# A change to a kernel

A Trainium2 kernel in Tile for eight cores. Each change is traced through the code before it is run; then its result is given, and at the end why.

## The inputs

From the reference program:

~~~python
D_MODEL = 1024
BATCH = 1
SEQ = 1024
DEPTH = 1
HEAD_DIM = 64
NSA_HEADS = 8
NSA_GROUPS = 2
NSA_REP = NSA_HEADS // NSA_GROUPS
CMP_BLOCK = 32
CMP_STRIDE = 16
CMP_HIDDEN = 256
SEL_BLOCK = 64
SEL_TOPK = 16
NSA_WINDOW = 512
NSA_QBLOCK = 128
SWA_HEADS = 8
SWA_KV_HEADS = 2
SWA_REP = SWA_HEADS // SWA_KV_HEADS
SWA_WINDOW = 128
SWA_QBLOCK = 128
D_FF = 4 * D_MODEL
NUM_BUCKETS = 32
MAX_DISTANCE = 1024
N_BIAS_HEADS = NSA_HEADS + SWA_HEADS
RMS_EPS = 1e-6
NSA_Q_DIM = NSA_HEADS * HEAD_DIM
NSA_KV_DIM = NSA_GROUPS * HEAD_DIM
SWA_Q_DIM = SWA_HEADS * HEAD_DIM
SWA_KV_DIM = SWA_KV_HEADS * HEAD_DIM
IN_SIZES = (NSA_Q_DIM,) + (NSA_KV_DIM,) * 6 + (3 * NSA_HEADS, SWA_Q_DIM, SWA_KV_DIM, SWA_KV_DIM, D_MODEL, D_MODEL)
IN_DIM = int(sum(IN_SIZES))
IN_OFFSETS = tuple(int(o) for o in np.cumsum(IN_SIZES)[:-1])
kernel_name = 'hybrid_nsa_swa_sink_gated_block'
_drawn_inputs = setup_float32
def setup_float32(seed: int = 0) -> dict:
    key = jax.random.key(0)
    ks = jax.random.split(key, 20)
    nrm = lambda k, shape, scale: jax.random.normal(k, shape, jnp.float32) * scale
    gain = lambda k: 1.0 + nrm(k, (DEPTH, D_MODEL), 0.05)
    cin = CMP_BLOCK * HEAD_DIM
    return {
        'x': nrm(ks[0], (BATCH, SEQ, D_MODEL), 1.0),
        'norm_mix_pre': gain(ks[1]),
        'norm_mix_post': gain(ks[2]),
        'norm_mlp_pre': gain(ks[3]),
        'norm_mlp_post': gain(ks[4]),
        'w_in': nrm(ks[5], (DEPTH, D_MODEL, IN_DIM), D_MODEL ** -0.5),
        'cmp_pos_k': nrm(ks[6], (DEPTH, CMP_BLOCK, HEAD_DIM), 0.5),
        'cmp_w1_k': nrm(ks[7], (DEPTH, cin, CMP_HIDDEN), cin ** -0.5),
        'cmp_w2_k': nrm(ks[8], (DEPTH, CMP_HIDDEN, HEAD_DIM), CMP_HIDDEN ** -0.5),
        'cmp_pos_v': nrm(ks[9], (DEPTH, CMP_BLOCK, HEAD_DIM), 0.5),
        'cmp_w1_v': nrm(ks[10], (DEPTH, cin, CMP_HIDDEN), cin ** -0.5),
        'cmp_w2_v': nrm(ks[11], (DEPTH, CMP_HIDDEN, HEAD_DIM), CMP_HIDDEN ** -0.5),
        'attn_sinks': nrm(ks[12], (DEPTH, SWA_HEADS), 0.5),
        'rel_bias': nrm(ks[13], (NUM_BUCKETS, N_BIAS_HEADS), 0.5),
        'w_up_nsa': nrm(ks[14], (DEPTH, NSA_Q_DIM, D_MODEL), NSA_Q_DIM ** -0.5),
        'w_up_swa': nrm(ks[15], (DEPTH, SWA_Q_DIM, D_MODEL), SWA_Q_DIM ** -0.5),
        'w_out': nrm(ks[16], (DEPTH, D_MODEL, D_MODEL), D_MODEL ** -0.5),
        'w_mlp_in': nrm(ks[17], (DEPTH, D_MODEL, D_FF), D_MODEL ** -0.5),
        'w_mlp_out': nrm(ks[18], (DEPTH, D_FF, D_MODEL), D_FF ** -0.5),
    }
def setup_float32(seed=0):
    import zlib
    import numpy as np
    out = dict(_drawn_inputs(seed))
    spreads = {}
    factors = {'attn_sinks': 8.0}
    for name, (base, spread) in spreads.items():
        noise = np.random.default_rng([zlib.crc32(name.encode()), seed]).standard_normal(out[name].shape)
        drawn = base * np.exp(spread * noise) if base else spread * noise
        out[name] = jnp.asarray(drawn.astype(out[name].dtype))
    for name, factor in factors.items():
        out[name] = (out[name] * factor).astype(out[name].dtype)
    return out
def setup_inputs():
    return {k: jnp.asarray(v).astype(jnp.bfloat16) for k, v in setup_float32(0).items()}
~~~

## The kernel

This version passes the check below. Parts that the changes do not touch are left out, as marked.

~~~python
import ml_dtypes
import numpy as np
from contextlib import ExitStack
import concourse.bass as bass
from concourse import mybir
from concourse.libnrt import (
    TRN2_NUM_CORES_PER_NODE,
    PhysicalAddress,
    get_dma_mask_from_physical,
    logical_to_physical_core_id,
)
BF = mybir.dt.bfloat16
F32 = mybir.dt.float32
ACT = mybir.ActivationFunctionType
ALU = mybir.AluOpType
AX = mybir.AxisListType
GROUPS = [list(range(8))]
EPS = 1e-6
MASKED = -1e30
DEN_MIN, DEN_MAX, BIAS_MAX = 1e-12, 1e20, 40.0
ALL_IN_RANGE = 128 * 32 + 32 * 16
GUARD_ENGINES = (mybir.EngineType.PE, mybir.EngineType.Activation, mybir.EngineType.DVE)
BRANCHES = ("win", "swa", "cmp", "slc")
OFF_Q, OFF_KV, OFF_GN, OFF_QS, OFF_GA, OFF_GB = 0, 512, 1280, 1304, 2072, 3096
BUCKET_STARTS = list(range(16)) + [16, 21, 27, 35, 46, 59, 77, 99, 128, 166, 216, 280, 363, 470, 609, 790]
def input_shard_spec():
    return {
        "x": (None, ("core_a", "core_b", "hbm"), None),
        "w_up_nsa": (None, None, "hbm"),
        "w_up_swa": (None, None, "hbm"),
        "w_out": (None, "hbm", None),
        "w_mlp_in": (None, None, "hbm"),
        "w_mlp_out": (None, "hbm", None),
    }
def bucket(d):
    return int(np.searchsorted(np.asarray(BUCKET_STARTS), d, side="right") - 1)
# ... lines 37 to 53 left out
def cmp_mask():
    n = np.arange(64)[:, None]
    i = np.arange(514)[None, :]
    return ((i >= 8 * n + 16) & (n < 63)).astype(ml_dtypes.bfloat16)
def bcast(ap, n):
    return ap.unsqueeze(len(ap.shape)).to_broadcast(list(ap.shape) + [n])
def core_of_rank(arm, rank):
    logical = arm.logical - arm.logical % 8 + rank
    return logical_to_physical_core_id(logical % TRN2_NUM_CORES_PER_NODE, arm.node_id_4 & 1, trn_type="TRN2")
def kernel(tc, ins, outs):
# ... lines 64 to 66 left out
    w_in_k = ins["w_in"][0].rearrange("(k p) c -> p k c", p=128)
    pid = nc.partition_id()
    rep = pid // 2
    half = pid % 2
# ... lines 71 to 78 left out
    with es:
# ... lines 80 to 85 left out
        dp = es.enter_context(tc.tile_pool(name="dp", bufs=1, space=bass.MemoryType.DRAM))
        e1 = ExitStack()
        bank = [e1.enter_context(tc.tile_pool(name="pbank", bufs=8, space=bass.MemoryType.PSUM))]
        def bank_tile(shape, dtype, name):
            return bank[0].tile(shape, dtype, name=name, tag="bank")
        def after(d, e):
            tc.add_manual_dep(d.ins, e.ins.name, mybir.DependencyInfo(mybir.DependencyClass.Sync, mybir.DependencyReason.DATA),
                              reason="keep the DMA queues short")
        class Exchange:
            def __init__(self, outs, sems):
                self.outs = [o[:] for o in outs]
                self.cm = tc.collective(replica_groups=GROUPS, shared_outs=self.outs, sems=sems)
                self.cc = self.cm.__enter__()
                self.free = list(self.cc.sems)
            def close(self):
                self.cm.__exit__(None, None, None)
            def gather(self, dst, src):
                sem = self.free.pop(0)
                inc = self.cc.remote_dma_broadcast_einops(dst, src, remote_sem=sem, repeat="R p f -> S p R f")
                self.cc.wait_inc(sem, inc, acquire=[dst])
            def scatter(self, dst, src):
                sem = self.free.pop(0)
                inc = self.cc.remote_dma_broadcast_einops(dst, src, remote_sem=sem, rearrange="R p S f -> S p R f")
                self.cc.wait_inc(sem, inc, acquire=[dst])
            def tell_entered(self, token):
                sem = self.free.pop(0)
                told = self.cc.remote_sem_update_broadcast(sem).ins
                self.told = (sem, told.remote_sem_inc(), token)
            def wait_entered(self):
                sem, inc, token = self.told
                self.cc.wait_inc(sem, inc, acquire=[token[:]])
            def swap_with_partner(self, dst, src):
                sem = self.free.pop(0)
                engines = set()
                for arm in tc.SwitchCoreId([mybir.EngineType.Pool], n=128):
                    me, peer = arm.pa.phys, core_of_rank(arm, arm.logical % 8 ^ 1)
                    mask = get_dma_mask_from_physical(me, peer)
                    to = PhysicalAddress.from_phys(peer)
                    self.cc.remote_dma(dst, src, remote_sem=sem, pid=to.pnc, routing_id=to.rid, dma_engine_mask=mask)
                    engines.add(bin(mask).count("1"))
                assert len(engines) == 1, engines
                self.cc.wait_inc(sem, engines.pop(), acquire=[dst])
            def send_to_rank0(self, dsts, srcs):
                def mask(arm, rank):
                    return get_dma_mask_from_physical(core_of_rank(arm, rank), core_of_rank(arm, 0))
# ... lines 131 to 141 left out
        u_all = cp.tile([128, 2, 8, 128], BF, name="u_all")
        uo, up_ = u_all[:, 0], u_all[:, 1]
        kvA = al.tile([128, 8, 520], BF, name="kvA")
        kvB = al.tile([128, 8, 520], BF, name="kvB")
        qr = al.tile([128, 8, 128], BF, name="qr")
        hr = al.tile([128, 8, 70], F32, name="hr")
        hT = al.tile([128, 8, 64], BF, name="hT")
        orT = cp.tile([128, 8, 256], BF, name="orT")
        first = Exchange([up_, kvA, kvB, qr, hr, hT, orT], 7)
        xt = cp.tile([128, 1024], BF, name="xt")
# ... lines 152 to 154 left out
        ident = cp.tile([128, 128], BF, name="ident")
        g_.dma_start(out=ident[:], in_=c_ident[:, :])
        gpre = al.tile([8, 128], BF, name="gpre")
        gpre2 = al.tile([8, 128], BF, name="gpre2")
        sy.dma_start(out=gpre[:], in_=ins["norm_mix_pre"][0].rearrange("(k p) -> k p", p=128))
        oh = al.tile([33, 2, 896], BF, name="oh")
        sy.dma_start(out=oh[:], in_=c_oh[bass.ds(half, 1)].rearrange("o b h c -> b (o h) c"))
        tab = al.tile([33, 16], BF, name="tab")
        v.memset(tab[32:33], MASKED)
        g_.dma_start(out=tab[0:32], in_=ins["rel_bias"][:, :])
        wA, wB = (al.tile([128, 8, 256], BF, name=nm) for nm in ("wA", "wB"))
        wQ = al.tile([128, 8, 512], BF, name="wQ")
# ... lines 167 to 170 left out
        wgn = al.tile([128, 8, 24], BF, name="wgn")
        later.append(sy.dma_start(out=wgn[:], in_=w_in_k[:, :, OFF_GN:OFF_GN + 24]))
        w1 = al.tile([128, 2, 2, 2, 256], BF, name="w1")
        pos = al.tile([32, 2, 2, 64], BF, name="pos")
        w2 = al.tile([128, 2, 2, 64], BF, name="w2")
        misc = al.tile([128, 644], BF, name="misc")
        flip, mask = misc[:, 0:128], misc[0:64, 128:642]
        later.append(sy.dma_start(out=misc[:], in_=c_misc[:, :]))
        def w1_dmas():
            for ty, nm in enumerate(("k", "v")):
                w1d = ins["cmp_w1_" + nm][0].rearrange("(m o d) h -> d m o h", m=4, d=64)
                for g in range(2):
                    sy.dma_start(out=w1[64 * g:64 * g + 64, ty].rearrange("d a i h -> d (a i) h").unsqueeze(2), in_=w1d[:, :, bass.ds(pid, 1), :])
        sinks = al.tile([128, 8], BF, name="sinks")
        lkv = [al.tile([128, 520], BF, name=f"lkv{i}") for i in range(2)]
        for loc in lkv:
            g_.memset(loc[:, 256:520], 1.0)
        hb = al.tile([128, 8, 70], F32, name="hb")
        g_.memset(hb[:, :, 63], 0.0)
        vc = al.tile([64, 132], BF, name="vc")
        g_.memset(vc[:], 1.0)
        qz = [[al.tile([128, 4, 2, 64], BF, name=f"q{i}{g}") for g in range(2)] for i in range(2)]
# ... lines 193 to 195 left out
        epst = cp.tile([128, 2], F32, name="epst")
        v.memset(epst[:, 0:1], EPS)
        v.memset(epst[:, 1:2], 4 * EPS)
        warm = cp.tile([128, 1], F32, name="warm")
        s.activation(warm[:], epst[:, 0:1], ACT.Sqrt)
        def rstd_of(ssq, scale, name, eps):
            r = cp.tile([128, 1], F32, name=name)
            s.activation(r[:], ssq[:], ACT.Sqrt, bias=eps, scale=scale)
            ri = cp.tile([128, 1], F32, name=name + "i")
            v.reciprocal(ri[:], r[:])
            return ri
        def square_sum(src, name):
            sq = cp.tile([128, 2], F32, name=name + "2")
            s.activation(junk[:, 0:512], src[:, 0:512], ACT.Square, accum_out=sq[:, 0:1])
            v.scalar_tensor_tensor(junk[:, 512:1024], src[:, 512:1024], 1.0, src[:, 512:1024], op0=ALU.mult, op1=ALU.mult, accum_out=sq[:, 1:2])
            sm = cp.tile([128, 1], F32, name=name)
            v.tensor_tensor(sm[:], sq[:, 0:1], sq[:, 1:2], op=ALU.add)
            return sm
        def scaled_rows(dst, src, r):
            v.tensor_scalar(dst[:, 0:640], src[:, 0:640], r[:], None, op0=ALU.mult)
            s.activation(dst[:, 640:1024], src[:, 640:1024], ACT.Copy, scale=r[:])
        def transposed_scaled(src, gcol, dst, cut=5):
            tps = []
            for lo, hi in ((0, cut), (cut, 8)):
                tp = bank_tile([128, 5, 128], BF, "tp")
                for k in range(lo, hi):
                    t.transpose(tp[:, k - lo, :], src[:, k * 128:(k + 1) * 128], ident[:])
                tps.append(tp)
            d = v.tensor_tensor(dst[:, 0:cut], tps[0][:, 0:cut], bcast(gT[:, gcol:gcol + cut], 128), op=ALU.mult)
            for k in range(cut, 8):
                s.activation(dst[:, k], tps[1][:, k - cut], ACT.Copy, scale=gT[:, gcol + k:gcol + k + 1])
            return d
        zero = cp.tile([128, 512], BF, name="zero")
        v.memset(zero[:], 0.0)
        def keep_warm(n):
            for _ in range(n):
                ps = bank_tile([128, 512], F32, "idle")
                t.matmul(ps[:], zero[:, 0:128], zero[:], start=True, stop=True)
        keep_warm(11)
        junk = cp.tile([128, 1024], BF, name="junk")
        rs0 = rstd_of(square_sum(xt, "ss"), 1.0 / 1024, "rs0", epst[:, 0:1])
        gT = cp.tile([128, 16], F32, name="gT")
        etm = al.tile([33, 4], BF, name="etm")
        v.tensor_copy(out=etm[:].unsqueeze(2), in_=tab[:].rearrange("b (a r) -> b a r", r=4)[:, :, bass.ds(rep, 1)])
        fps = []
        for hk in range(2):
# ... lines 242 to 244 left out
            t.matmul(fy[:, 192:384], etm[:, 2:4], oh[:, hk, 704:896], start=True, stop=True)
            fps.append((fx, fy))
        gp_ps = bank_tile([128, 16], BF, "gp_ps")
        t.transpose(gp_ps[:, 0:8], gpre[0:8, :], ident[0:8, 0:8])
        un = cp.tile([128, 1024], BF, name="un")
# ... lines 250 to 255 left out
        g_.dma_start(out=gpre2[:], in_=ins["norm_mlp_pre"][0].rearrange("(k p) -> k p", p=128))
        for ty, nm in enumerate(("k", "v")):
            g_.dma_start(out=pos[:, ty, 0, :], in_=ins["cmp_pos_" + nm][0])
            g_.dma_start(out=w2[:, ty], in_=ins["cmp_w2_" + nm][0].rearrange("(h p) d -> p h d", p=128))
        g_.dma_start(out=sinks[:], in_=ins["attn_sinks"][0].unsqueeze(0).to_broadcast([128, 8]))
        uu = (uo, up_)
        fsb = al.tile([2, 2, 896], BF, name="fsb")
# ... lines 263 to 266 left out
        fd = dp.tile([2, 2, 896], BF, name="fd")
        sy.dma_start(out=fd[:], in_=fsb[:])
        fda = fd[:]
        hank = al.tile([128, 2, 832], BF, name="hank")
        w1_dmas()
        for hk in range(2):
            skew = bass.AP(tensor=fda.tensor, offset=fda.offset + hk * 896, ap=[[1, 64], [1792, 2], [1, 832]])
            sy.dma_start(out=hank[64 * (1 - hk):64 * (1 - hk) + 64], in_=skew)
        sel = al.tile([128, 2, 8], BF, name="sel")
        for i in range(2):
            v.tensor_copy(out=sel[:, i].unsqueeze(2), in_=ident[:].rearrange("p (m c) -> p m c", c=8)[:, bass.ds(half * 8, 8), bass.ds(rep + 4 * i, 1)])
        s.activation(warm[:], epst[:, 0:1], ACT.Exp)
        def kv_banks():
            return [bank_tile([128, 2, 128], F32, "kvp") for _ in range(2)]
        def kv_matmuls(ps, w, q):
            for k in range(8):
                t.matmul(ps[0][:, q], w[:, k, 0:128], uu[q][:, k, :], start=(k == 0 and q == 0), stop=(k == 7), skip_group_check=True)
            for k in range(8):
                t.matmul(ps[1][:, q], uu[q][:, k, :], w[:, k, 128:256], start=(k == 0 and q == 0), stop=(k == 7), skip_group_check=True)
        def kv_out(ps, i, every):
            loc = lkv[i]
            s.activation(loc[:, 0:256].rearrange("p (t c) -> p t c", t=2), ps[0][:], ACT.Copy)
            d = v.tensor_copy(out=loc[:, 256:520].rearrange("p (t c) -> p t c", t=2)[:, :, 2:130], in_=ps[1][:])
            first.gather(every[:], loc[:])
            return d
        def q_matmuls(q):
            for k4 in range(2):
                for r in range(4):
                    wr = wQ[:].rearrange("p k (g r d) -> p k g r d", g=2, r=4)[:, :, :, r, :]
                    for k in range(4 * k4, 4 * k4 + 4):
                        for g in range(2):
                            t.matmul(qp[r % 2][64 * g:64 * g + 64, r // 2, q, :], wr[:, k, g], uu[q][:, k, :],
                                     start=(k == 0 and q == 0 and r < 2), stop=(k == 7), skip_group_check=True)
        psA = kv_banks()
        kv_matmuls(psA, wA, 0)
        pos_ps = bank_tile([128, 2, 32], BF, "pos_ps")
        def positions():
            for ty in range(2):
                v.tensor_copy(out=pos[:, ty, 1], in_=pos[:, ty, 0])
                t.transpose(pos_ps[:, ty], pos[:, ty].rearrange("o g d -> o (g d)"), ident[0:32, 0:32])
            posT = al.tile([128, 2, 32], F32, name="posT")
            v.tensor_copy(out=posT[:], in_=pos_ps[:])
            posc = al.tile([128, 2, 2, 2], F32, name="posc")
            v.tensor_copy(out=posc[:].rearrange("p y a i -> p y (a i)").unsqueeze(3), in_=posT[:].rearrange("p y (m o) -> p y m o", m=4)[:, :, :, bass.ds(pid, 1)])
            return posc
        qp = [bank_tile([128, 2, 2, 128], F32, "qp") for _ in range(2)]
        q_matmuls(0)
        kv_matmuls(psA, wA, 1)
        kv_out(psA, 0, kvA)
        qsrc = al.tile([128, 4, 2, 2, 64], BF, name="qsrc")
        q_matmuls(1)
        for r in range(4):
            src = qp[r % 2][:, r // 2].rearrange("p q (h j) -> p h q j", h=2)
            if r % 2 == 0:
                v.tensor_copy(out=qsrc[:, r], in_=src)
            else:
                s.activation(qsrc[:, r], src, ACT.Copy)
        first.scatter(qr[:], qsrc[:].rearrange("p r h q j -> p (r h) (q j)"))
        posc = positions()
        psB = kv_banks()
        for q in range(2):
            kv_matmuls(psB, wB, q)
        lastB = kv_out(psB, 1, kvB)
        def key_tile(hi, kt):
            return 2 * (kt // 2) + hi, (kt % 2) ^ hi
        def k_of(kvx, hi, kt):
            r, q = key_tile(hi, kt)
            return kvx[:, r, 128 * q:128 * q + 128]
        def v_of(kvx, hi, kt, g):
            r, q = key_tile(hi, kt)
            o = 256 + 132 * q + 1 + 65 * g
            return kvx[:, r, o:o + 65]
# ... lines 339 to 345 left out
        ebs = al.tile([128, 2, 512], BF, name="ebs")
        ebn = al.tile([128, 2, 320], BF, name="ebn")
        ebw = al.tile([128, 2, 128], BF, name="ebw")
# ... lines 349 to 356 left out
        gnt = al.tile([24, 2, 2, 64], BF, name="gnt")
        s.activation(gnt[:], gnp[:].rearrange("p q (h j) -> p h q j", h=2), ACT.Tanh, scale=0.5)
        def gates_for_heads():
            gtp = pac.tile([128, 2, 24], BF, name="gtp", tag="acc")
            for h in range(2):
                t.transpose(gtp[:, h, :], gnt[:, h].rearrange("p q j -> p (q j)"), ident[0:24, 0:24])
            for h in range(2):
                for g in range(2):
                    v.tensor_copy(out=hb[:, :, 64:70].rearrange("p (r h) (g b) -> p h g r b", h=2, g=2)[:, h, g],
                                  in_=gtp[:, h, :].rearrange("p (g r b) -> p g r b", g=2, r=4)[:, g])
        floor = al.tile([128, 4, 2, 4], F32, name="floor")
        g_.memset(floor[:], DEN_MIN)
        g_.tensor_scalar(floor[:, 2, :, 0], misc[:, 642:644][:, bass.ds(half, 1)].to_broadcast([128, 2]), -DEN_MIN, DEN_MIN, op0=ALU.mult, op1=ALU.add)
        ones = al.tile([128, 1], BF, name="ones")
        g_.memset(ones[:], 1.0)
        tok = al.tile([32, 16], BF, name="tok")
        tok2 = al.tile([32, 16], BF, name="tok2")
        tcnt = al.tile([32, 1], F32, name="tcnt")
        tcntb = al.tile([32, 1], BF, name="tcntb")
        def check_biases():
            v.tensor_scalar(tok[:], tab[0:32], BIAS_MAX, None, op0=ALU.is_le)
            v.scalar_tensor_tensor(tok2[:], tab[0:32], -BIAS_MAX, tok[:], op0=ALU.is_ge, op1=ALU.mult, accum_out=tcnt[:])
            v.tensor_copy(out=tcntb[:], in_=tcnt[:])
        dens = al.tile([128, 4, 2, 4], F32, name="dens")
        keep_warm(5)
        esink = al.tile([128, 8], F32, name="esink")
        s.activation(esink[:], sinks[:], ACT.Exp)
        qT = [[q[:].rearrange("p k q j -> p (k q j)") for q in qs] for qs in qz]
        def queries(i):
            q4 = qr[:].rearrange("p (k i) (q j) -> p k i q j", i=2, q=2)[:, :, i]
            for g in range(2):
                q = qz[i][g]
                p0 = slice(64 * g, 64 * g + 64)
                if i == 0:
                    v.tensor_copy(out=q[p0], in_=q4[p0])
                else:
                    for tl in range(2):
                        s.activation(q[p0, :, tl, :], q4[p0, :, 1 - tl, :], ACT.Copy)
        queries(0)
        xc = al.tile([128, 2, 2, 64], BF, name="xc")
        xp = al.tile([128, 2, 2, 2, 64], BF, name="xp")
        def compress_inputs():
            kca = kvA[:].rearrange("p (k i) f -> p k i f", i=2)[:, :, 0, 0:256].rearrange("p k (q m c) -> p k q m c", q=2, c=8)
            for i in range(2):
                for q in range(2):
                    v.tensor_copy(out=xc[:, 0, i].rearrange("p (k q n) -> p k q n", k=4, q=2)[:, :, q].unsqueeze(3),
                                  in_=kca[:, :, q, bass.ds(half * 8, 8), bass.ds(rep + 4 * i, 1)])
            vsel = psm.tile([128, 8, 2, 8], F32, name="vsel", tag="sm")
            for tt in range(8):
                r, q = key_tile(0, tt)
                t.matmul(vsel[:, tt].rearrange("p i n -> p (i n)"), kvA[:, r, 256 + 132 * q + 2:256 + 132 * q + 130],
                         sel[:].rearrange("p i n -> p (i n)"), start=(tt == 0), stop=True, skip_group_check=True)
            v.tensor_copy(out=xc[:, 1].rearrange("p i (t n) -> p t i n", t=8), in_=vsel[:])
            for ab in range(2):
                v.tensor_tensor(xp[:, ab].rearrange("p y i n -> p y i n")[:, :, :, 0:63], xc[:, :, :, ab:63 + ab], bcast(posc[:, :, ab], 63), op=ALU.add)
        def hidden_partials():
            hp = [psm.tile([128, 2, 2, 64], F32, name="hp", tag="sm") for g in range(2)]
            for ty in range(2):
                for ht in range(2):
                    for ab in range(2):
                        for i in range(2):
                            for g in range(2):
                                t.matmul(hp[g][:, ht, ty, 0:63], w1[64 * g:64 * g + 64, ty, ab, i, 128 * ht:128 * ht + 128],
                                         xp[64 * g:64 * g + 64, ab, ty, i, 0:63],
                                         start=(i == 0 and ht == 0 and ty == 0 and ab == 0), stop=(ab == 1 and i == 1), skip_group_check=True)
            for g in range(2):
                dst = hb[:, :, 0:63].rearrange("p (h y g) n -> p g h y n", y=2, g=2)[:, g]
                (s.copy if g else v.tensor_copy)(out=dst, in_=hp[g][:, :, :, 0:63])
            first.scatter(hr[:], hb[:])
        def hidden_gelu():
            h4 = al.tile([128, 4, 64], F32, name="h4")
            g_.tensor_tensor(h4[:], hr[:, 0:4, 0:64], hr[:, 4:8, 0:64], op=ALU.add)
            h2 = al.tile([128, 2, 64], F32, name="h2")
            g_.tensor_tensor(h2[:], h4[:, 0:2], h4[:, 2:4], op=ALU.add)
            hx = al.tile([128, 64], F32, name="hx")
            g_.tensor_tensor(hx[:], h2[:, 0], h2[:, 1], op=ALU.add)
            hq = al.tile([128, 64], F32, name="hq")
            g_.tensor_tensor(hq[:], hx[:], hx[:], op=ALU.mult)
            g_.tensor_scalar(hq[:], hq[:], 0.044715, 1.0, op0=ALU.mult, op1=ALU.add)
            g_.tensor_tensor(hq[:], hq[:], hx[:], op=ALU.mult)
            return hx, hq
        def hidden_out(hx, hq):
            ht_ = al.tile([128, 64], F32, name="ht_")
            s.activation(ht_[:], hq[:], ACT.Tanh, scale=0.7978845608028654)
            g_.tensor_scalar(ht_[:], ht_[:], 0.5, 0.5, op0=ALU.mult, op1=ALU.add)
            hg = al.tile([128, 64], BF, name="hg")
            g_.tensor_tensor(hg[:], ht_[:], hx[:], op=ALU.mult)
            first.gather(hT[:], hg[:])
        kcT = al.tile([128, 64], BF, name="kcT")
        def compressed_kv():
            kvc = pmm.tile([128, 2, 512], F32, name="kvc", tag="mm")
            for g in range(2):
                for ht in range(2):
                    t.matmul(kvc[64 * g:64 * g + 64, 0, 0:64], w2[:, 0, ht, :], hT[:, 4 * ht + g, :], start=(ht == 0), stop=(ht == 1), skip_group_check=True)
            for g in range(2):
                for ht in range(2):
                    t.matmul(kvc[0:64, 1, 64 * g:64 * g + 64], hT[:, 4 * ht + 2 + g, :], w2[:, 1, ht, :], start=(ht == 0 and g == 0), stop=(ht == 1), skip_group_check=True)
            v.tensor_copy(out=kcT[:], in_=kvc[:, 0, 0:64])
            v.tensor_copy(out=vc[:, 2:130], in_=kvc[0:64, 1, 0:128])
        bulk = []
        def load(dst, src, dep=None):
            d = sy.dma_start(out=dst, in_=src)
            for e in ([bulk[-2]] if len(bulk) >= 2 else []) + ([dep] if dep is not None else []):
                after(d, e)
            bulk.append(d)
        wG = [wp.tile([128, 8, 512], BF, name=f"wG{i}") for i in range(2)]
        for ab, o in ((1, OFF_GB), (0, OFF_GA)):
            for i in range(2):
                load(wG[ab][:, 4 * i:4 * i + 4], w_in_k[:, 4 * i:4 * i + 4, bass.ds(half * 512 + o, 512)], dep=lastB)
        wup = [None, None]
        for ab, nm in ((1, "w_up_swa"), (0, "w_up_nsa")):
            wt = wp.tile([128, 4, 512], BF, name=nm)
            wv = ins[nm][0].rearrange("(g r d) c -> g d r c", g=2, r=4)
            for g in range(2):
                load(wt[64 * g:64 * g + 64], wv[g])
            wup[ab] = wt
        wout = wp.tile([128, 4, 1024], BF, name="wout")
        wov = ins["w_out"][0].rearrange("(k p) c -> p k c", p=128)
        for i in range(2):
            load(wout[:, 2 * i:2 * i + 2], wov[:, 2 * i:2 * i + 2])
        gB = []
        for nm in ("norm_mix_post", "norm_mlp_post"):
            gb = wp.tile([128, 1024], BF, name="gB" + nm)
            load(gb[:], ins[nm][0].unsqueeze(0).to_broadcast([128, 1024]))
            gB.append(gb)
        w1v = ins["w_mlp_in"][0].rearrange("(k p) c -> p k c", p=128)
        w2v = ins["w_mlp_out"][0].rearrange("(k p) c -> p k c", p=128)
        wm1 = [wp.tile([128, 8, 512], BF, name=f"wm1_{i}") for i in range(4)]
        def load_wm1(pieces, dep=None):
            for n in pieces:
                i, k = n // 2, n % 2
                load(wm1[i][:, 4 * k:4 * k + 4], w1v[:, 4 * k:4 * k + 4, 512 * i:512 * i + 512], dep=dep)
        load_wm1(range(3))
        e1.close()
        e2 = ExitStack()
        pmm = e2.enter_context(tc.tile_pool(name="pmm", bufs=2, space=bass.MemoryType.PSUM, reuse_waits="tile"))
        pac = e2.enter_context(tc.tile_pool(name="pac", bufs=1, space=bass.MemoryType.PSUM, reuse_waits="tile"))
        psm = e2.enter_context(tc.tile_pool(name="psm", bufs=2, space=bass.MemoryType.PSUM, reuse_waits="tile"))
        gsel = al.tile([128, 3, 2, 4], F32, name="gsel")
        esel = al.tile([128, 2], F32, name="esel")
        def gate_values():
            for b in range(3):
                v.tensor_scalar(gsel[:, b], hr[:, :, 64:70].rearrange("p (k i) (g b) -> p g k i b", i=2, b=3)[:, :, :, 0, b], 0.5, 0.5, op0=ALU.mult, op1=ALU.add)
            v.tensor_copy(out=esel[:].unsqueeze(2), in_=esink[:].rearrange("p (g r) -> p g r", g=2)[:, :, bass.ds(rep, 1)])
        class Branch:
            def __init__(self, nm, gate, sink=False):
                self.nm, self.gate, self.sink = nm, gate, sink
                self.acc = None
                self.o = al.tile([128, 4, 2, 64], BF, name="o" + nm)
                self.den = dens[:, BRANCHES.index(nm)]
            def sums(self, sink_term=None):
                base = self.acc[:]
                dn = bass.AP(tensor=base.tensor, offset=base.offset, ap=[base.ap[0], [577, 2], [66, 4]])
                if self.sink:
                    v.tensor_tensor(self.den, dn, bcast(esel[:], 4) if sink_term is None else sink_term, op=ALU.add)
                else:
                    v.tensor_scalar(self.den, dn, 1e-30, None, op0=ALU.max)
            def normalize(self, cf=None):
                a4 = self.acc[:, :, 0:264].rearrange("p g (q c) -> p g q c", c=66)[:, :, :, 1:65]
                if cf is None:
                    cf = ap_.tile([128, 2, 4], F32, name="cf")[:]
                    v.reciprocal(cf, self.den)
                    if self.gate is not None:
                        v.tensor_tensor(cf, cf, gsel[:, self.gate], op=ALU.mult)
                v.tensor_tensor(self.o[:].rearrange("p q g d -> p g q d"), a4, bcast(cf, 64), op=ALU.mult)
            def finish(self):
                self.sums()
                self.normalize()
        class Step:
            rows = 128
            def __init__(self, br, kvx, hi, q, eb, bias, width, kts):
                self.br, self.kvx, self.hi, self.q, self.eb, self.bias = br, kvx, hi, q, eb, bias
                self.parts, off = [], 0
                for kt in kts:
                    j0, j1 = 64 * kt, min(512, 64 * kt + width)
                    self.parts.append((kt, j0, j1, off))
                    off += j1 - j0
                self.n = off
                self.first = kts[0] == 0
                self.last = kts[-1] == 7
            def scores(self):
                self.st = pmm.tile([128, 2, 512], F32, name="st", tag="mm")
                for kt, j0, j1, off in self.parts:
                    for g in range(2):
                        t.matmul(self.st[:, g, off:off + j1 - j0], k_of(self.kvx, self.hi, kt), self.q[g][:, j0:j1], start=True, stop=True)
            def full_scores(self, less=None):
                self.st = pmm.tile([128, 2, 512], F32, name="st", tag="mm")
# ... lines 544 to 556 left out
            def max_into(self, mx):
                for kt, j0, j1, off in self.parts:
                    w = mx[:, :, j0:j1]
                    v.tensor_tensor(w, w, self.st[:, :, off:off + j1 - j0], op=ALU.max)
            def full_exp(self):
                self.pt = ap_.tile([128, 2, 512], BF, name="pt")
                s.activation(self.pt[:, :, 0:self.n], self.st[:, :, 0:self.n], ACT.Exp, scale=0.125)
            def exp(self):
                n = self.n
                self.pt = ap_.tile([128, 2, 512], BF, name="pt")
                s.activation(self.pt[:, :, 0:n], self.st[:, :, 0:n], ACT.Exp, scale=0.125)
                for kt, j0, j1, off in self.parts:
                    w = self.pt[:, :, off:off + j1 - j0]
                    v.tensor_tensor(w, w, self.eb[:, :, 0:j1 - j0], op=ALU.mult)
            def products(self):
                if self.first:
                    self.br.acc = pac.tile([128, 2, 512], F32, name="acc", tag="acc")
                pieces = [(g, qt, kt, off - j0, max(j0, 128 * qt), min(j1, 128 * qt + 128))
                          for kt, j0, j1, off in self.parts for g in range(2) for qt in range(4)]
                pieces = sorted((p for p in pieces if p[4] < p[5]), key=lambda p: p[4] - p[5])
                for g, qt, kt, o, a, b in pieces:
                    t.matmul(self.br.acc[a - 128 * qt:b - 128 * qt, g, 66 * qt + g:66 * qt + g + 65], self.pt[:, g, o + a:o + b],
                             v_of(self.kvx, self.hi, kt, g), start=(kt == 0 and qt == 0), stop=(kt == 7), skip_group_check=True)
        pc = al.tile([64, 2, 512], BF, name="pc")
        class CmpStep:
            last = True
            rows = 64
            def __init__(self, br, q):
                self.br, self.q = br, q
            def scores(self):
                self.st = pmm.tile([64, 2, 512], F32, name="stc", tag="mm")
                for g in range(2):
                    t.matmul(self.st[:, g, :], kcT[:], self.q[g], start=True, stop=True)
            def full_scores(self, less=None):
                self.st = pmm.tile([64, 2, 512], F32, name="stc", tag="mm")
                for g in range(2):
                    t.matmul(self.st[:, g, :], kcT[:], self.q[g], start=True, stop=True, skip_group_check=True)
                    t.matmul(self.st[:, g, :], ident[0:64, 0:64], away[:], start=False, stop=True, skip_group_check=True)
                    if less is not None:
                        for qt in range(4):
                            t.matmul(self.st[:, g, 128 * qt:128 * qt + 128], less[:, g, qt, 0:64], ident[:], start=False, stop=True, skip_group_check=True)
            def max_into(self, mx):
                v.tensor_tensor(mx[0:64], mx[0:64], self.st[:], op=ALU.max)
            def full_exp(self):
                self.pt = pc
                s.activation(self.pt[:], self.st[:], ACT.Exp, scale=0.125)
            def exp(self):
                self.pt = pc
                for g in range(2):
                    s.activation(self.pt[:, g], self.st[:, g], ACT.Exp, scale=0.125)
                    v.tensor_tensor(self.pt[:, g, :], self.pt[:, g, :], mask[:, bass.ds(half, 512)], op=ALU.mult)
            def products(self):
                self.br.acc = pmm.tile([128, 2, 512], F32, name="accc", tag="mm")
                for g in range(2):
                    for qt in range(4):
                        t.matmul(self.br.acc[:, g, 66 * qt + g:66 * qt + g + 65], self.pt[:, g, 128 * qt:128 * qt + 128], vc[:, 1 + 65 * g:66 + 65 * g],
                                 start=(qt == 0), stop=True, skip_group_check=True)
        def evacuate(ps, w, k4, engine_copy):
            engine_copy(out=oS[:, k4, 0, w].rearrange("p k q j -> p k (q j)"), in_=ps)
        def for_odd_cores(w):
            for q in range(2):
                v.tensor_copy(out=oS[:, :, 1, w, q, :], in_=oS[:, :, 0, w, 1 - q, :])
        def transposed(dst, qts, os_, first_, last):
            for i, o in enumerate(os_):
                for n, qt in enumerate(qts):
                    t.matmul(dst[:, n, :], o[:, qt].rearrange("p g d -> p (g d)"), ident[:], start=(first_ and i == 0 and n == 0),
                             stop=(last and i == len(os_) - 1), skip_group_check=True)
        def swa_out():
            ps = pmm.tile([128, 4, 128], F32, name="ops", tag="mm")
            transposed(ps, range(4), [swa.o], True, True)
            evacuate(ps[:], 0, slice(0, 4), v.tensor_copy)
            for_odd_cores(0)
        def nsa_banks():
            return pmm.tile([128, 2, 128], F32, name="opsa", tag="mm"), pac.tile([128, 2, 128], F32, name="opsb", tag="acc")
        def nsa_transposed(ps, os_, first_, last):
            for h in range(2):
                transposed(ps[h], (2 * h, 2 * h + 1), os_, first_, last)
        def nsa_out(ps, second_copy):
            evacuate(ps[0][:], 1, slice(0, 2), v.tensor_copy)
            evacuate(ps[1][:], 1, slice(2, 4), second_copy)
            for_odd_cores(1)
        def guarded_softmax(br, steps):
# ... lines 639 to 644 left out
            row = ap_.tile([128, 2, 4], F32, name="row")
            for g in range(2):
                tp = psm.tile([128, 4, 128], BF, name="tpx", tag="sm")
# ... lines 648 to 653 left out
            some = ap_.tile([128, 2, 4], F32, name="some")
            v.tensor_scalar(some[:], row[:], MASKED, None, op0=ALU.is_gt)
            neg = ap_.tile([128, 2, 4], BF, name="neg")
# ... lines 657 to 664 left out
            if br.sink:
                sk = ap_.tile([128, 2, 4], F32, name="sk")
# ... lines 667 to 676 left out
        gts = [cp.tile([128, 4, 256], BF, name=f"gt{ab}") for ab in range(2)]
        def gate_work(chunks):
            if True:
                for ab, c2 in chunks:
                    gp = psm.tile([128, 2, 256], F32, name="gp", tag="sm")
                    for ct in range(2):
                        for k in range(8):
                            c = 2 * c2 + ct
                            t.matmul(gp[:, ct, :].rearrange("p (q j) -> p q j", q=2), wG[ab][:, k, 128 * c:128 * c + 128], u_all[:, :, k, :],
                                     start=(k == 0 and ct == 0), stop=(k == 7), skip_group_check=True)
                            if k % 2 == 1:
                                if True:
                                    if (ct, k) == (1, 7):
                                        ready.append((gts[ab][:, 2 * c2:2 * c2 + 2], gp))
                                    yield
        filler = gate_work(((1, 0), (1, 1), (0, 0)))
        ready = []
        def gate_tanh():
            while ready:
                dst, gp = ready.pop()
                s.activation(dst, gp[:], ACT.Tanh, scale=0.5)
        def fill(n):
            for _ in range(n):
                next(filler, None)
        oS = al.tile([128, 4, 2, 2, 2, 64], BF, name="oS")
        hcell = []
        idle_ps = []
        def idle(n):
            if not idle_ps:
                idle_ps.append(psm.tile([128, 512], F32, name="idle", tag="sm"))
            for _ in range(n):
                t.matmul(idle_ps[0][:], zero[:, 0:128], zero[:], start=True, stop=True)
        hooks = {
            0: lambda: (compress_inputs(), gates_for_heads(), idle(1)),
            1: lambda: (idle(6), hidden_partials()),
            2: lambda: (queries(1), check_biases()),
            4: lambda: (hcell.extend(hidden_gelu()), gate_values()),
            5: lambda: hidden_out(*hcell),
            10: compressed_kv,
        }
        steps[0].scores()
        for i, st in enumerate(steps):
            if i + 1 < len(steps):
                steps[i + 1].scores()
            st.exp()
            gate_tanh()
            if i in hooks:
                hooks[i]()
            if i:
                steps[i - 1].products()
                if steps[i - 1].last and steps[i - 1].br is not slc:
                    steps[i - 1].br.finish()
            if i >= 1 and st is not steps[-1]:
                fill(2 if i < 8 else 1)
            if i == 8:
                swa_out()
        steps[-1].products()
        slc.sums()
        cmpr.sums()
        rc = ap_.tile([128, 2, 2, 4], F32, name="rc")
        v.reciprocal(rc[:], dens[:, 2:4])
        fine = al.tile([128, 32], F32, name="fine")
        cnt = al.tile([128, 1], F32, name="cnt")
        cntb = al.tile([128, 1], BF, name="cntb")
# ... lines 741 to 744 left out
        slc.normalize(rc[:, 1])
        v.tensor_copy(out=cntb[:], in_=cnt[:])
        cmpr.normalize(rc[:, 0])
        fill(6)
        total = psm.tile([1, 1], F32, name="total", tag="sm")
        t.matmul(total[:], cntb[:], ones[:], start=True, stop=False)
        t.matmul(total[:], tcntb[:], ones[0:32], start=False, stop=True)
        count = al.tile([1, 1], mybir.dt.int32, name="count")
        v.tensor_copy(out=count[:], in_=total[:])
        ops = nsa_banks()
        nsa_transposed(ops, [win.o, slc.o], True, False)
        gate_tanh()
        nsa_transposed(ops, [cmpr.o], False, True)
        nsa_out(ops, s.copy)
        in_range = nc.values_load(count[0:1, 0:1], engines=GUARD_ENGINES)
        def last_gates():
            for _ in gate_work(((0, 1),)):
                pass
            gate_tanh()
        with tc.If(in_range == ALL_IN_RANGE, preferred_fallthrough_block=True) as safe:
            last_gates()
            ps = psm.tile([128, 512], F32, name="idle", tag="sm")
            for _ in range(7):
                t.matmul(ps[:], zero[:, 0:128], zero[:], start=True, stop=True)
        with safe.Else():
            last_gates()
            v.tensor_scalar(hank[:], hank[:], 8.0, None, op0=ALU.mult)
            away = al.tile([64, 512], BF, name="away")
            v.tensor_scalar(away[:], mask[:, bass.ds(half, 512)], 1.0, -8 * MASKED, op0=ALU.subtract, op1=ALU.mult)
            sink8 = al.tile([128, 2], F32, name="sink8")
            v.tensor_scalar(sink8[:].unsqueeze(2), sinks[:].rearrange("p (g r) -> p g r", g=2)[:, :, bass.ds(rep, 1)], 8.0, None, op0=ALU.mult)
            for br in (win, swa, slc, cmpr):
                guarded_softmax(br, [st for st in steps if st.br is br])
# ... lines 778 to 785 left out
        bank[0] = es.enter_context(tc.tile_pool(name="pbank2", bufs=8, space=bass.MemoryType.PSUM, reuse_waits="tile"))
        second_in = {nm: cp.tile(sh, BF, name=nm) for nm, sh in (("zrcv", [128, 2, 512]), ("u2_1", [128, 8, 128]), ("frcv", [128, 2, 512]))}
        entered = [cp.tile([128, 1], BF, name=f"entered{i}") for i in range(2)]
# ... lines 789 to 793 left out
        wm2 = [m2p.tile([128, 4, 1024], BF, name=f"wm2_{i}") for i in range(4)]
        def load_wm2(pieces, dep):
            for n in pieces:
                i, k = n // 2, n % 2
                load(wm2[i][:, 2 * k:2 * k + 2], w2v[:, 4 * i + 2 * k:4 * i + 2 * k + 2, :], dep=dep)
        fin = [m2p.tile([128, 8, 256], BF, name=f"fin{c}") for c in range(4)]
        second = Exchange(list(second_in.values()) + [entered[0]], 4)
        second.tell_entered(entered[0])
        ysw = cp.tile([128, 4, 256], BF, name="ysw")
        yT = cp.tile([128, 4, 256], BF, name="yT")
        for ab in (1, 0):
            orx = orT[:, :, 128 * (1 - ab):128 * (1 - ab) + 128]
            y1 = (yT, ysw)[ab]
# ... lines 807 to 818 left out
        def pair_sum(matmuls, nm, columns, early):
            part = [bank_tile([128, 512], F32, nm + "p") for _ in range(2)]
            snd = cp.tile([128, 2, 512], BF, name=nm + "snd")
# ... lines 822 to 829 left out
            def add_partner():
                for ps, c in zip(own, columns):
                    t.matmul(ps[:], ident[:], rcv[:, c], start=False, stop=True)
                    yield
# ... lines 834 to 844 left out
        def normed(ps, nm, products=()):
            nonlocal rz_i
            sq = cp.tile([128, len(ps)], F32, name=nm + "sq")
            for n, part in enumerate(ps):
                s.activation(junk[:, 0:part.shape[1]], part[:], ACT.Square, accum_out=sq[:, n:n + 1])
                if n < len(products):
                    products[n]()
            sm = cp.tile([128, 1], F32, name=nm + "sm")
            rz_i = v.tensor_reduce(sm[:], sq[:], axis=AX.X, op=ALU.add)
            return sm
        def z_part(ps, q, columns, last):
            for k in range(4):
                t.matmul(ps[:], yT[:, k, 128 * q:128 * q + 128], wout[:, k, columns], start=(k == 0), stop=(last and k == 3))
        z = pair_sum(z_part, "z", (slice(0, 512), slice(512, 1024)), False)
        zg = cp.tile([128, 1024], BF, name="zg")
        lo, hi = slice(0, 512), slice(512, 1024)
        products = [lambda: v.tensor_tensor(zg[:, hi], z[1][:], gB[0][:, hi], op=ALU.mult),
                    lambda: v.tensor_tensor(zg[:, lo], z[0][:], gB[0][:, lo], op=ALU.mult)]
        rz = rstd_of(normed(z, "nz", products), 1.0 / 1024, "rz", epst[:, 1:2])
        keep_warm(11)
        load_wm1((6, 7), rz_i)
        load_wm2(range(8), rz_i)
        h1 = cp.tile([128, 1024], BF, name="h1")
# ... lines 868 to 870 left out
        u2 = [cp.tile([128, 8, 128], BF, name="u2_0"), second_in["u2_1"]]
        transposed_scaled(h1, 8, u2[0])
        second.swap_with_partner(u2[1][:], u2[0][:])
        v2 = cp.tile([128, 1], F32, name="v2")
        v.tensor_scalar(v2[:], square_sum(h1, "ss2")[:], 1.0 / 1024, EPS, op0=ALU.mult, op1=ALU.add)
        eps2 = cp.tile([128, 1], F32, name="eps2")
# ... lines 877 to 879 left out
        hid = m2p.tile([128, 16, 2, 128], BF, name="hid")
        for q, i in [(0, 0), (0, 1), (1, 0), (1, 1), (0, 2), (1, 2), (0, 3), (1, 3)]:
# ... lines 882 to 885 left out
            rl = bp.tile([128, 4, 128], BF, name="rl")
            s.activation(rl[:], ps[:], ACT.Relu)
            v.tensor_tensor(hid[:, 4 * i:4 * i + 4, q], rl[:], rl[:], op=ALU.mult)
        def f_part(ps, q, columns, last):
            for k in range(16):
                t.matmul(ps[:], hid[:, k, q, :], wm2[k // 4][:, k % 4, columns], start=(k == 0), stop=(last and k == 15))
        fg = cp.tile([128, 1024], F32, name="fg")
        fsq = cp.tile([128, 3], F32, name="fsq")
        scaled_f = []
        def f_ready(ps, c):
            n = len(scaled_f)
            s.activation(junk[:, 0:c.stop - c.start], ps[:], ACT.Square, accum_out=fsq[:, n:n + 1])
            scaled_f.append(lambda: v.tensor_tensor(fg[:, c], ps[:], gB[1][:, c], op=ALU.mult))
            if c.stop < 1024:
                scaled_f[-1]()
# ... lines 901 to 905 left out
        fsm = cp.tile([128, 1], F32, name="fsm")
# ... lines 907 to 909 left out
        ho = cp.tile([128, 1024], BF, name="ho")
        for c in range(4):
            cs = slice(256 * c, 256 * c + 256)
            v.scalar_tensor_tensor(ho[:, cs], fg[:, cs], rf[:], h1[:, cs], op0=ALU.mult, op1=ALU.add)
        third.send_to_rank0(fin, [ho[:, 256 * c:256 * c + 256] for c in range(4)])
        third.wait_entered()
        third.close()
        ov = out.rearrange("(r j h) d -> h j r d", r=8, h=2)
        for c in range(4):
            for h in range(2):
                s.dma_start(out=ov[h, :, 0, 256 * c:256 * c + 256], in_=ho[64 * h:64 * h + 64, 256 * c:256 * c + 256])
        for c in range(4):
            for h in range(2):
                sy.dma_start(out=ov[h, :, 1:8, 256 * c:256 * c + 256], in_=fin[c][64 * h:64 * h + 64, 1:8])
~~~

## The check

Each version is built for the chip and then run in the instruction-level simulator with its race detector on. The run must end, and the outputs must be finite and agree with the reference within bounds. A version can fail by a data race, a semaphore race, a deadlock, NaN or inf, wrong values, a read of memory that it has not written, or a refusal by the build. The simulator fills memory that was never written with NaN and refuses most reads of bytes that still belong to an earlier tile. Tile gives a tile its slot at its first write; tiles of one tag take their slots in the order in which the code first writes them, while other ready work may be reordered; a deadlock over slots is found when the kernel is built.

## Change 1, to the kernel above

~~~diff
--- before.py
+++ after.py
@@ -300,6 +300,7 @@
         psA = kv_banks()
         kv_matmuls(psA, wA, 0)
         pos_ps = bank_tile([128, 2, 32], BF, "pos_ps")
+        posc_i = None
         def positions():
             for ty in range(2):
                 v.tensor_copy(out=pos[:, ty, 1], in_=pos[:, ty, 0])
@@ -307,7 +308,8 @@
             posT = al.tile([128, 2, 32], F32, name="posT")
             v.tensor_copy(out=posT[:], in_=pos_ps[:])
             posc = al.tile([128, 2, 2, 2], F32, name="posc")
-            v.tensor_copy(out=posc[:].rearrange("p y a i -> p y (a i)").unsqueeze(3), in_=posT[:].rearrange("p y (m o) -> p y m o", m=4)[:, :, :, bass.ds(pid, 1)])
+            nonlocal posc_i
+            posc_i = v.tensor_copy(out=posc[:].rearrange("p y a i -> p y (a i)").unsqueeze(3), in_=posT[:].rearrange("p y (m o) -> p y m o", m=4)[:, :, :, bass.ds(pid, 1)])
             return posc
         qp = [bank_tile([128, 2, 2, 128], F32, "qp") for _ in range(2)]
         q_matmuls(0)
@@ -406,22 +408,22 @@
                 r, q = key_tile(0, tt)
                 t.matmul(vsel[:, tt].rearrange("p i n -> p (i n)"), kvA[:, r, 256 + 132 * q + 2:256 + 132 * q + 130],
                          sel[:].rearrange("p i n -> p (i n)"), start=(tt == 0), stop=True, skip_group_check=True)
+            gates_for_heads()
             v.tensor_copy(out=xc[:, 1].rearrange("p i (t n) -> p t i n", t=8), in_=vsel[:])
             for ab in range(2):
                 v.tensor_tensor(xp[:, ab].rearrange("p y i n -> p y i n")[:, :, :, 0:63], xc[:, :, :, ab:63 + ab], bcast(posc[:, :, ab], 63), op=ALU.add)
         def hidden_partials():
-            hp = [psm.tile([128, 2, 2, 64], F32, name="hp", tag="sm") for g in range(2)]
+            hp = pac.tile([128, 2, 2, 2, 128], F32, name="hp", tag="acc")
             for ty in range(2):
                 for ht in range(2):
                     for ab in range(2):
                         for i in range(2):
                             for g in range(2):
-                                t.matmul(hp[g][:, ht, ty, 0:63], w1[64 * g:64 * g + 64, ty, ab, i, 128 * ht:128 * ht + 128],
+                                t.matmul(hp[:, g, ht, ty, 0:63], w1[64 * g:64 * g + 64, ty, ab, i, 128 * ht:128 * ht + 128],
                                          xp[64 * g:64 * g + 64, ab, ty, i, 0:63],
                                          start=(i == 0 and ht == 0 and ty == 0 and ab == 0), stop=(ab == 1 and i == 1), skip_group_check=True)
             for g in range(2):
-                dst = hb[:, :, 0:63].rearrange("p (h y g) n -> p g h y n", y=2, g=2)[:, g]
-                (s.copy if g else v.tensor_copy)(out=dst, in_=hp[g][:, :, :, 0:63])
+                v.tensor_copy(out=hb[:, :, 0:63].rearrange("p (h y g) n -> p g h y n", y=2, g=2)[:, g], in_=hp[:, g, :, :, 0:63])
             first.scatter(hr[:], hb[:])
         def hidden_gelu():
             h4 = al.tile([128, 4, 64], F32, name="h4")
@@ -462,7 +464,7 @@
         wG = [wp.tile([128, 8, 512], BF, name=f"wG{i}") for i in range(2)]
         for ab, o in ((1, OFF_GB), (0, OFF_GA)):
             for i in range(2):
-                load(wG[ab][:, 4 * i:4 * i + 4], w_in_k[:, 4 * i:4 * i + 4, bass.ds(half * 512 + o, 512)], dep=lastB)
+                load(wG[ab][:, 4 * i:4 * i + 4], w_in_k[:, 4 * i:4 * i + 4, bass.ds(half * 512 + o, 512)], dep=posc_i if ab else lastB)
         wup = [None, None]
         for ab, nm in ((1, "w_up_swa"), (0, "w_up_nsa")):
             wt = wp.tile([128, 4, 512], BF, name=nm)
@@ -700,20 +702,15 @@
                 next(filler, None)
         oS = al.tile([128, 4, 2, 2, 2, 64], BF, name="oS")
         hcell = []
-        idle_ps = []
-        def idle(n):
-            if not idle_ps:
-                idle_ps.append(psm.tile([128, 512], F32, name="idle", tag="sm"))
-            for _ in range(n):
-                t.matmul(idle_ps[0][:], zero[:, 0:128], zero[:], start=True, stop=True)
         hooks = {
-            0: lambda: (compress_inputs(), gates_for_heads(), idle(1)),
-            1: lambda: (idle(6), hidden_partials()),
+            0: lambda: compress_inputs(),
+            1: lambda: (fill(8), hidden_partials(), gate_tanh(), fill(3)),
             2: lambda: (queries(1), check_biases()),
             4: lambda: (hcell.extend(hidden_gelu()), gate_values()),
             5: lambda: hidden_out(*hcell),
             10: compressed_kv,
         }
+        FILL = (0, 0, 0, 1, 0, 1, 1, 1, 1, 1, 1, 0, 0)
         steps[0].scores()
         for i, st in enumerate(steps):
             if i + 1 < len(steps):
@@ -727,7 +724,7 @@
                 if steps[i - 1].last and steps[i - 1].br is not slc:
                     steps[i - 1].br.finish()
             if i >= 1 and st is not steps[-1]:
-                fill(2 if i < 8 else 1)
+                fill(FILL[i])
             if i == 8:
                 swa_out()
         steps[-1].products()
@@ -745,7 +742,7 @@
         slc.normalize(rc[:, 1])
         v.tensor_copy(out=cntb[:], in_=cnt[:])
         cmpr.normalize(rc[:, 0])
-        fill(6)
+        fill(99)
         total = psm.tile([1, 1], F32, name="total", tag="sm")
         t.matmul(total[:], cntb[:], ones[:], start=True, stop=False)
         t.matmul(total[:], tcntb[:], ones[0:32], start=False, stop=True)
@@ -915,9 +912,9 @@
         third.wait_entered()
         third.close()
         ov = out.rearrange("(r j h) d -> h j r d", r=8, h=2)
-        for c in range(4):
+        for n in range(2):
             for h in range(2):
-                s.dma_start(out=ov[h, :, 0, 256 * c:256 * c + 256], in_=ho[64 * h:64 * h + 64, 256 * c:256 * c + 256])
+                s.dma_start(out=ov[h, :, 0, 512 * n:512 * n + 512], in_=ho[64 * h:64 * h + 64, 512 * n:512 * n + 512])
         for c in range(4):
             for h in range(2):
                 sy.dma_start(out=ov[h, :, 1:8, 256 * c:256 * c + 256], in_=fin[c][64 * h:64 * h + 64, 1:8])
~~~

### Trace

1. The hunks in order.
   - `posc_i = None`, then `nonlocal posc_i` set to the `posc` tensor_copy.
   - `gates_for_heads()` moves into `compress_inputs`, between the `vsel` matmuls and the copy of `vsel`.
   - `hp` goes from two tiles of psm tag "sm" to one `[128, 2, 2, 2, 128]` F32 tile of pac tag "acc". Both copies to `hb` are now on the Vector engine.
   - The `wG[1]` loads depend on `posc_i` instead of `lastB`.
   - `idle` and its psm tile are removed; hooks 0 and 1 change, and hook 1 calls `fill(8)`, `gate_tanh()`, `fill(3)`.
   - A `FILL` tuple of 13 entries replaces `2 if i < 8 else 1`.
   - `fill(6)` becomes `fill(99)`.
   - The final Scalar-queue stores change from four columns of 256 to two of 512.

2. Is `posc_i` bound and usable when the loads are written? `posc_i = None` stands in the body of `kernel`, and `positions` is nested there, so `nonlocal` resolves. The declaration precedes the only use of the name in that function. `posc = positions()` is called before `psB` and well before the `wG` loop. `after` uses `e.ins.name`; `lastB` is also the result of a `v.tensor_copy`, returned by `kv_out`, so the object kind matches. For ab=1 both loads wait on the `posc` copy; for ab=0 both wait on `lastB`. The `wG` tiles are first written by these loads, and nothing reads them before. The `posc` copy needs `pos`, loaded on the gpsimd queue, plus two transposes, and none of these waits on a `wG` load. No cycle arises.

3. Banks of the second-phase pools. pmm: 2 slots of `[128,2,512]` F32 = 4096 B, 4 banks. pac: 1 slot; `acc` is 4096 B, and `hp` is 2·2·2·128·4 = 4096 B per partition, 2 banks. psm: 2 slots of one bank. The total is 8 banks, as before; `hp` does not enlarge the tag.

4. Does one matmul group stay within a bank, and does a start flag clear another group? The g step is 2·2·128 = 512 words, exactly 2 KiB, so g=0 is the first bank and g=1 the second. Within g, (ht, ty) blocks begin at words 0, 128, 256, 384, each 63 wide. For ty=ht=ab=i=0, g=0 then g=1 each issue start=True once, each in its own bank. The block (ty=0, ht=1) begins with start=False on clear bits and overwrites; then ab, i add. The last trip ty=ht=ab=i=1 adds to block 384. The Trainium skill on PSUM describes this idiom: first_mm only on the bank's first matmul, with disjoint columns for later groups.

5. The two g matmuls use row tiles 0 and 64. Can they collide now that one tile holds both? The skill states that row tiles may not write the same bank at once. The g index selects different banks, so every write from row tile 0 is in bank one and every write from row tile 64 is in bank two. The clash needs a shared bank, and there is none.

6. Reads of `hp`: `hp[:, g, :, :, 0:63]` has shape [128, 2 (ht), 2 (ty), 63]; the destination after `[:, g]` is [128, h, y, 63]. They agree. Columns 63..127 of each block are unwritten and also unread. `hb[:, :, 63]` was memset, 64:70 is written by `gates_for_heads` in hook 0, and 0:63 here, so the scatter sends full rows. The Vector engine may read PSUM and write F32 to SBUF.

7. Slots of tag "acc" (one slot): `gtp` at hook 0, `hp` at hook 1, then `acc` from `steps[0].products()`, which at i=1 comes after the hook. `gtp` is released by its four Vector copies, `hp` by its two. Could the Vector queue be stuck on something behind `products`? At i=1 its earlier work includes the exp multiply of step 1, the `vsel` copy and the `xp` additions, none needing an `acc` tile. `gtp`'s transposes follow the `vsel` matmuls and need `gnt`, a Scalar result from before the steps. The chain runs forward only. The moved gate copies also sit between the `vsel` matmuls and the `vsel` copy on Vector, where they need only `gtp`.

8. Slots of tag "sm" (two slots). The filler yields at odd k, so 4 per ct and 8 per chunk, 24 for three chunks. `vsel` takes one slot. `fill(8)` runs chunk (1,0) whole in `gp1` and appends it to `ready` before the 8th yield. After `hidden_partials`, `gate_tanh()` evacuates `gp1`. `fill(3)` starts `gp2`, which takes the slot of the copied `vsel`. Since `hp` no longer needs "sm", nothing sits between them.

9. The `FILL` trips. Old counts: seven steps of 2 = 14, then one each from i=8, then `fill(6)`. To total 24 the middle gives 4, i=8..11, so 13 steps are implied; the list itself is in left-out lines. Index 12 is the last step and is skipped, and the tuple has 13 entries, valid up to 14 steps. New: 11 after i=1; i=3 → 12; i=5,6,7,8 → 13,14,15,16, finishing `gp2`. The `gate_tanh()` at i=9 evacuates it before i=9's fill starts `gp3` in the slot of `gp1`. i=10 gives 18; i=11 gives 0.

10. `fill(99)`: six more yields complete `gp3` and append it; the next call ends the generator, and `next(filler, None)` returns None thereafter. `total` then takes the slot of `gp2`, already read. The later `gate_tanh()` reads `gp3` before `last_gates`. All of `gts[1]` and the first half of `gts[0]` are written; the rest is `last_gates`.

11. Early `fill(8)`: it reads `wG[1]` and `u_all`. The first comes from loads that Tile tracks; `u_all` was already read by the key/value matmuls for both q. If PE stalls for the load, that load needs nothing from later PE work. Removed `idle` matmuls wrote only a scratch tile that nothing printed reads.

12. The exchange order is unchanged: `first` pops semaphores for kvA, qr, kvB, hr, hT in the same sequence. The removed pieces carried no waits of the collective.

13. Final stores: n=0,1 gives columns 0:512 and 512:1024, h=0,1 the partition halves; all of `ho` is covered once, at index 0 of the r axis. The other stores take 1:8, disjoint. The `ho` stores have 64-partition sources with matching [64, 512] destinations. `ho` is fully written by the four chunk instructions, and Tile orders the wider reads after them.

14. Weighing: no fault was found. The riskiest new access is the single `hp` tile in the one-slot "acc" tag with two row tiles; the 512-word g step, and its place between `gtp` and the first `acc`, close it. The remaining doubt is the unseen step list against the 13-entry `FILL`, which the old fill counts support. The forecast is a pass.

Verdict before the run: it passes the check (chance of passing: 90 in 100).

### Result

The version passed the check.

## Why change 1 passed

A near version read memory that it had not written, or went out of bounds:

~~~text
concourse.bass_interp.WorkerFailure: Worker process crashed during simulation: 1 (exit code 1), 2 (exit code 1), 3 (exit code 1), 4 (exit code 1), 5 (exit code 1), 6 (exit code 1), 8 (exit code 1)
Worker 1 raised RuntimeError: Attempt to read data for sbuf tensor gt0_733 (id: 86) accessed memory that's uninitialized
(The other workers' errors are in this exception's `raised`, and on stderr.)
~~~

From that version to this one:

~~~diff
--- before.py
+++ after.py
@@ -711,5 +711,5 @@
             10: compressed_kv,
         }
-        FILL = (0, 0, 0, 1, 0, 1, 1, 0, 1, 0, 1, 0, 0)
+        FILL = (0, 0, 0, 1, 0, 1, 1, 1, 1, 1, 1, 0, 0)
         steps[0].scores()
         for i, st in enumerate(steps):
@@ -743,5 +743,5 @@
         v.tensor_copy(out=cntb[:], in_=cnt[:])
         cmpr.normalize(rc[:, 0])
-        fill(6)
+        fill(99)
         total = psm.tile([1, 1], F32, name="total", tag="sm")
         t.matmul(total[:], cntb[:], ones[:], start=True, stop=False)
~~~

The easiest place to break is the number of `fill` calls. Each chunk of `gate_work` yields 8 times, so three chunks need 24 steps. `ready.append` runs on (ct, k) == (1, 7), just before a chunk's last yield, and only appended entries reach `gate_tanh`, the writer of `gts`.

Here hook 1 gives 8 + 3 = 11, and `FILL` adds 7 (indices 3 and 5 to 10), making 18. `fill(99)` supplies the last 6, and `next(filler, None)` absorbs the surplus. Chunk (0, 0) is therefore appended, and the `gate_tanh()` after `nsa_transposed` writes `gts[0][:, 0:2]`.

The near version's `FILL` adds only 5. Then 11 + 5 + 6 = 22: chunk (0, 0) stops two steps short and is never appended, while `last_gates` covers only (0, 1). The message names `gt0_733` as uninitialized, and `gts[0]` is the tile created with the name `gt0`; the instruction that reads it is not printed.

The rule comes from the code and the checker: half of `gts[0]` is written only if the filler runs 24 steps. Either hunk alone would give at least 24 (not run).

`hp` is also sound: its g step is 512 words, one bank, so the two row tiles never share one.

On a chip. No chip run of this version is shown, and a pass in the simulator leaves that open.

The trace in hindsight. The forecast was right. Steps 8 to 10 decided it, with 24 yields, 18 before the tail and the rest from `fill(99)`.

One overstatement, in step 9: "so 13 steps are implied". The old counts are 14 + x + 6 with 24 needed, so x is at least 4 and the list has at least 13 steps; surplus calls would be absorbed. "Index 12 is the last step and is skipped" rests on that guess, since the `steps` list is left out. The pass shows that `FILL` was never indexed past its end, so at most 14 steps.

Step 14 named `hp` as the riskiest access, though the near version failed on the fill total. The pass settles the doubt about the list for the checker.

To carry over. When generator work is spread over hooks and a per-step table, add up all calls against its yields, and check that the append feeding the consumer is reached before the buffer is read. A draining call with a default, such as `fill(99)`, closes the shortfall here.
